# A change to a kernel

A Trainium2 kernel in Tile for eight cores. Each change is traced through the code before it is run; then its result is given, and at the end why.

## The inputs

From the reference program:

~~~python
D_MODEL = 1024
BATCH = 1
SEQ = 256
DEPTH = 1
DEC_BATCH = 1
DEC_SEQ = 1024
PAST_LEN = 256
GRID_W = 64
NA_HEADS = 8
NA_HEAD_DIM = D_MODEL // 16
NA_WIDTH = NA_HEADS * NA_HEAD_DIM
NA_KH = 8
NA_KW = 16
POOL_WINDOWS = (2, 4, 8, 16)
POOL_GROUPS = 4
POOL_WIDTH = D_MODEL // 4
POOL_GROUP_DIM = POOL_WIDTH // POOL_GROUPS
CONV_WIDTH = D_MODEL // 4
CONV_K = 31
N_BRANCH = 3
N_IN = 3 * NA_WIDTH + POOL_WIDTH + 2 * CONV_WIDTH + N_BRANCH * D_MODEL
FFN_HIDDEN = ((8 * D_MODEL + 3 * 256 - 1) // (3 * 256)) * 256
N_MOD = 6
EPS = 1e-6
NEG_INF = -1e30
kernel_name = "hybrid_na_pool_conv_prefix_dit_step"
_drawn_inputs = setup_float32
def setup_float32(seed: int = 0) -> dict:
    key = jax.random.key(0)
    ks = jax.random.split(key, 32)
    def nrm(k, shape, scale):
        return scale * jax.random.normal(k, shape, jnp.float32)
    D = D_MODEL
    kv_shape = (DEC_BATCH, DEPTH, PAST_LEN, NA_HEADS, NA_HEAD_DIM)
    return {
        "x_prompt": nrm(ks[0], (BATCH, SEQ, D), 1.0),
        "x_sample": nrm(ks[1], (DEC_BATCH, DEC_SEQ, D), 1.0),
        "cache_k": nrm(ks[2], kv_shape, 1.0),
        "cache_v": nrm(ks[3], kv_shape, 1.0),
        "c": nrm(ks[4], (DEC_BATCH, D), 1.0),
        "c_ctx": nrm(ks[5], (D,), 1.0),
        "w_mod": nrm(ks[6], (DEPTH, D, N_MOD * D), 0.5 * D ** -0.5),
        "b_mod": nrm(ks[7], (DEPTH, N_MOD * D), 0.02),
        "norm1_g": 1.0 + nrm(ks[8], (DEPTH, D), 0.05),
        "norm2_g": 1.0 + nrm(ks[9], (DEPTH, D), 0.05),
        "w_in": nrm(ks[10], (DEPTH, D, N_IN), D ** -0.5),
        "b_gate": nrm(ks[11], (DEPTH, N_BRANCH * D), 0.02),
        "rpb": nrm(ks[12], (DEPTH, NA_HEADS, 2 * NA_KH - 1, 2 * NA_KW - 1), 0.1),
        "w_oa": nrm(ks[13], (DEPTH, NA_WIDTH, D), NA_WIDTH ** -0.5),
        "w_pool": nrm(ks[14], (DEPTH, POOL_GROUPS, POOL_GROUP_DIM, POOL_GROUP_DIM), POOL_GROUP_DIM ** -0.5),
        "pool_scale": 1.0 + nrm(ks[15], (DEPTH, POOL_WIDTH), 0.05),
        "w_ob": nrm(ks[16], (DEPTH, POOL_WIDTH, D), POOL_WIDTH ** -0.5),
        "w_dw": nrm(ks[17], (DEPTH, CONV_K, CONV_WIDTH), CONV_K ** -0.5),
        "b_dw": nrm(ks[18], (DEPTH, CONV_WIDTH), 0.02),
        "conv_norm_g": 1.0 + nrm(ks[19], (DEPTH, CONV_WIDTH), 0.05),
        "conv_norm_b": nrm(ks[20], (DEPTH, CONV_WIDTH), 0.02),
        "w_oc": nrm(ks[21], (DEPTH, CONV_WIDTH, D), CONV_WIDTH ** -0.5),
        "w_out": nrm(ks[22], (DEPTH, D, D), D ** -0.5),
        "w_gu": nrm(ks[23], (DEPTH, D, 2 * FFN_HIDDEN), D ** -0.5),
        "w_down": nrm(ks[24], (DEPTH, FFN_HIDDEN, D), FFN_HIDDEN ** -0.5),
        "final_g": 1.0 + nrm(ks[25], (D,), 0.05),
    }
def setup_float32(seed=0):
    import zlib
    import numpy as np
    out = dict(_drawn_inputs(seed))
    spreads = {}
    factors = {'cache_k': 6.071,
     'cache_v': 5.044,
     'norm2_g': 3.706,
     'b_gate': 8.0,
     'rpb': 64.0,
     'pool_scale': 7.856,
     'b_dw': 8.0,
     'conv_norm_g': 8.0,
     'conv_norm_b': 33.991}
    for name, (base, spread) in spreads.items():
        noise = np.random.default_rng([zlib.crc32(name.encode()), seed]).standard_normal(out[name].shape)
        drawn = base * np.exp(spread * noise) if base else spread * noise
        out[name] = __import__('jax').numpy.asarray(drawn.astype(out[name].dtype))
    for name, factor in factors.items():
        out[name] = (out[name] * factor).astype(out[name].dtype)
    return out
def setup_inputs():
    return {k: jnp.asarray(v).astype(jnp.bfloat16) for k, v in setup_float32(0).items()}
~~~

## The kernel

This version passes the check below. Parts that the changes do not touch are left out, as marked.

~~~python
import numpy as np
from concourse import bass, mybir
from concourse.masks import make_identity
from concourse.kernels.custom_comms.mesh import (
    tile_mesh_allgather_device,
    tile_mesh_alltoall_device,
)
BF = mybir.dt.bfloat16
F32 = mybir.dt.float32
ALU = mybir.AluOpType
AF = mybir.ActivationFunctionType
# ... lines 12 to 18 stand in the diff
        "cache_k": (None, None, None, eight, None),
        "cache_v": (None, None, None, eight, None),
        "rpb": (None, eight, None, None),
    }
def _tables():
    cq = np.arange(64)[:, None]
    ck = np.arange(64)[None, :]
    st = np.clip(cq - 8, 0, 48)
# ... lines 27 to 33 left out
    for r in range(8):
        for g, w in enumerate((2, 4, 8, 16)):
# ... lines 36 to 41 left out
def kernel(tc, ins, outs):
    nc = tc.nc
    V, S, G, T = nc.vector, nc.scalar, nc.gpsimd, nc.tensor
    pid = nc.partition_id()
# ... lines 46 to 49 left out
    rpad_d = nc.dram_tensor("rpad_d", [15, 128], BF)
    xs_d = ins["x_sample"][0]
    xp_d = ins["x_prompt"][0]
    wmod = ins["w_mod"][0]
    w_in = ins["w_in"][0]
    PE = mybir.EngineType.PE
    sync_dep = mybir.DependencyInfo(mybir.DependencyClass.Sync, mybir.DependencyReason.DATA)
    with tc.tile_pool(name="c", bufs=1) as cp, \
         tc.tile_pool(name="w", bufs=NW) as wpool, \
         tc.tile_pool(name="t", bufs=2) as tp, \
         tc.tile_pool(name="ps", bufs=1, space=bass.MemoryType.PSUM) as pp, \
         tc.manual_schedule(engines={PE, mybir.EngineType.Activation, mybir.EngineType.DVE, mybir.EngineType.SP}):
        def mm():
            return pp.tile([128, 512], F32, name="mm", tag="mm", bufs=3)
        def mmb():
            return pp.tile([128, 1024], BF, name="mmb", tag="mm", bufs=3)
        def mm2():
            return pp.tile([128, 1024], F32, name="sp", tag="sp", bufs=2)
        issued = []
        def wload(src, shape, after=None):
            t = wpool.tile(shape, BF, name="wt", tag="w")
            d = nc.sync.dma_start(out=t[:], in_=src)
            if len(issued) >= 3:
                tc.add_manual_dep(d.ins, issued[-3].ins.name, sync_dep, reason="queue depth")
            if after is not None:
                tc.add_manual_dep(d.ins, after.ins.name, sync_dep, reason="exchange first")
            issued.append(d)
# ... lines 77 to 94 stand in the diff
            nc.sync.dma_start(out=xh[16 * i:16 * i + 16, :], in_=src[bass.ds(off, 16), :])
        idb = cp.tile([128, 128], BF, name="idb")
        make_identity(nc, idb[:])
        mhalf = cp.tile([128, 1], F32, name="mhalf")
        V.memset(mhalf[:], -0.5)
        epsc = cp.tile([128, 1], F32, name="epsc")
        V.memset(epsc[:], 1e-6)
        warm = cp.tile([1, 1], F32, name="warm")
        S.activation(warm[:], epsc[0:1, :], AF.Tanh)
        o256 = cp.tile([128, 128], BF, name="o256")
        V.memset(o256[:], 1.0 / 256)
        o1024 = cp.tile([128, 128], BF, name="o1024")
        V.memset(o1024[:], 1.0 / 1024)
        onef = cp.tile([128, 128], F32, name="onef")
        V.memset(onef[:], 1.0)
        wbd = cp.tile([128, 2, 128], BF, name="wbd")
        V.memset(wbd[:], 0.0)
        rp = cp.tile([15, 128], BF, name="rp")
# ... lines 113 to 134 stand in the diff
            al = cp.tile([128, 8, 2 * nb], F32, name=name + "a")
            tile_mesh_allgather_device(tc, al[:], m[:], "R p f -> S p R f", replica_groups=GROUPS, stream=name)
            return al[:].rearrange("p r (b q) -> p (r b) q", q=2), ev
# ... lines 138 to 144 stand in the diff
            n = ins[nm].shape[1] // 128
            nc.sync.dma_start(out=vr[row:row + n, :], in_=ins[nm][0].rearrange("(a p) -> a p", p=128))
            row += n
        nc.sync.dma_start(out=vr[40:102, :], in_=ins["w_dw"][0].rearrange("k (c p) -> (k c) p", p=128))
        nc.sync.dma_start(out=vr[102:110, :], in_=ins["final_g"][:].rearrange("(a p) -> a p", p=128))
        wq.append(win_tile(256 * 3))
        hm = cp.tile([128, 2], F32, name="hm")
        nc.sync.dma_start(out=hm[:], in_=hm_d[bass.ds(pid, 1), :, :].rearrange("o p c -> (o p) c"))
        nc.sync.dma_start(out=rp[:, 48:79], in_=ins["rpb"][0, 0])
        wq.append(win_tile(256 * 4))
# ... lines 155 to 157 left out
        nc.sync.dma_start(out=kcr[:], in_=ins["cache_k"][0, 0, :, 0, :].rearrange("(a p) d -> p a d", p=128))
        wq.append(win_tile(256 * 5))
        nc.sync.dma_start(out=rpad_d[:, :], in_=rp[:])
        vc = cp.tile([128, 2, 64], BF, name="vc")
        nc.sync.dma_start(out=vc[:], in_=ins["cache_v"][0, 0, :, 0, :].rearrange("(a p) d -> p a d", p=128))
        wc = {1: win_tile(1536 + 256), 2: win_tile(1536 + 512)}
        skew = bass.AP(tensor=rpad_d[:, :].tensor, offset=0, ap=[[1, 64], [128, 15], [1, 64]])
        nc.sync.dma_start(out=bb[0:64, 0:15, :], in_=skew)
        nc.sync.dma_start(out=bb[64:128, 1:16, :], in_=skew)
        wc[0] = win_tile(1536)
        wm2 = wload(wmod[:, bass.ds(pid * 512 + 2048, 256)].rearrange("(p j) n -> p j n", j=8), [128, 8, 256])
        wm3 = wload(wmod[:, bass.ds(pid * 512 + 2304, 256)].rearrange("(p j) n -> p j n", j=8), [128, 8, 256])
        for g in range(4):
            h = g % 2
            nc.sync.dma_start(out=wbd[64 * h:64 * h + 64, g // 2, 64 * h:64 * h + 64], in_=ins["w_pool"][0, g])
# ... lines 173 to 204 stand in the diff
        V.tensor_tensor(A1[:], A1[:], two(B1[:]), op=ALU.add)
        V.tensor_tensor(s1[:], a1[:, 0:8, :], two(bmt[:, 0:8]), op=ALU.add)
        for k in range(4):
            for (q, c, n) in ((0, 0, 128), (1, 128, 32)):
                a, b = (k, k + 4)
                o = k * 160 + c
                V.tensor_scalar(hT[:, a, 32 + c:32 + c + n], phs[0][:, o:o + n], A1[:, a, q:q + 1], s1[:, a, q:q + 1], op0=ALU.mult, op1=ALU.add)
                S.activation(hT[:, b, 32 + c:32 + c + n], phs[1][:, o:o + n], AF.Identity, scale=A1[:, b, q:q + 1], bias=s1[:, b, q:q + 1])
        send = cp.tile([64, 8, 480], BF, name="send", tag="send")
        def qkv(t):
# ... lines 215 to 221 stand in the diff
            for h in range(2):
                dst = send[:, h0 + h:h0 + h + 3:2, o:o + 160]
                s_ = pv2[64 * h:64 * h + 64, :, :]
                if t % 2:
                    (V.tensor_scalar_mul(dst, s_, 0.125) if t < 2 else V.tensor_copy(dst, s_))
                else:
                    (S.mul(dst, s_, 0.125) if t < 2 else S.copy(dst, s_))
        qkv(0)
        xnh = norm1(xh, 64, "h", "xnh")
        qkv(1)
        qkv(2)
        ph = mmb()
        phv = ph[:, 0:512].rearrange("p (k n) -> p k n", k=8)
        for k in range(8):
            T.transpose(phv[:, k, :], xnh[:, 128 * k:128 * k + 128], idb[0:64, 0:64])
        for i, c in enumerate((0, 16, 192, 208)):
            q = 1 - i % 2
            dst = hT[:, :, c:c + 16]
            V.tensor_tensor(dst, phv[:, :, 16 * i:16 * i + 16], A1[:, :, q:q + 1].to_broadcast((128, 8, 16)), op=ALU.mult)
            V.tensor_tensor(dst, dst, s1[:, :, q:q + 1].to_broadcast((128, 8, 16)), op=ALU.add)
# ... lines 242 to 245 left out
        pv = mmb()
        T.transpose(pv[:, 0:110], vr[:, :], idb[0:110, 0:110])
        qkv(5)
        recv = cp.tile([64, 8, 480], BF, name="recv", tag="recv")
        tile_mesh_alltoall_device(tc, recv[:], send[:], replica_groups=GROUPS, stream="qkv")
        vt = cp.tile([128, 110], F32, name="vt")
        V.tensor_copy(vt[:], pv[:, 0:110])
# ... lines 253 to 259 stand in the diff
            n = min(8, 31 - k0)
            G.tensor_tensor(dg[:, k0:k0 + n, :], idb[:].unsqueeze(1).to_broadcast((128, n, 128)),
                            vt[:, 41 + 2 * k0:40 + 2 * (k0 + n):2].unsqueeze(2).to_broadcast((128, n, 128)), op=ALU.mult)
        def proj224(w):
            ps = mm()
            o = ps[:, 0:448].rearrange("p (b n) -> p b n", b=2)
            for b in range(2):
# ... lines 267 to 273 left out
        S.activation(th[:], cg, AF.Tanh, scale=0.5)
        hw = cp.tile([128, 2, 224], BF, name="hw")
        for (a, o, n) in segs:
            V.scalar_tensor_tensor(hw[:, :, o:o + n], th[:, :, a:a + n], 1.0, ca[:, :, a:a + n], op0=ALU.add, op1=ALU.mult)
        pw = cp.tile([128, 2, 224], F32, name="pw")
        pin = proj224(wc[0])
        for (a, o, n) in segs:
            S.copy(pw[:, :, o:o + n], pin[:, :, a:a + n])
        pkv = mmb()
        for kind in range(2):
            for h in range(8):
                o = 512 * kind + 64 * h
                c = 160 * (kind + 1) + 128
                T.transpose(pkv[0:32, o:o + 64], send[:, h, c:c + 32], idb[0:64, 0:64])
        kvo = cp.tile([32, 1024], BF, name="kvo", tag="kvo")
        S.copy(kvo[:], pkv[0:32, :])
        xT = cp.tile([128, 8, 160], BF, name="xT")
        for k0 in (0, 4):
            ph = mmb()
            for k in range(k0, k0 + 4):
                o = (k - k0) * 160
                cs = slice(128 * k, 128 * k + 128)
                T.transpose(ph[:, o:o + 128], xl[:, cs], idb[:])
                T.transpose(ph[:, o + 128:o + 160], xc32[:, cs], idb[0:32, 0:32])
            S.copy(xT[:, k0:k0 + 4, :].rearrange("p k n -> p (k n)"), ph[:, 0:640])
        kcT = cp.tile([64, 256], BF, name="kcT")
        pk = mmb()
        for a in range(2):
            T.transpose(pk[0:64, 128 * a:128 * a + 128], kcr[:, a, :], idb[:])
# ... lines 303 to 305 left out
        V.tensor_tensor(bb[:], bb[:], neg[:, 0:64].unsqueeze(1).to_broadcast((128, 16, 64)), op=ALU.add)
# ... lines 307 to 310 left out
        def gate(t):
            ps = mm()
            for b in range(2):
                for k in range(8):
                    T.matmul(ps[:, 160 * b:160 * b + 160], wg[t][:, k, 128 * b:128 * b + 128], hT[:, k, 32:192], start=(k == 0), stop=(k == 7))
            for b in range(2):
                i = 2 * t + b
                S.activation(gt[:, i, :], ps[:, 160 * b:160 * b + 160], AF.Tanh, scale=0.5, bias=vt[:, 8 + i:9 + i])
        def pool_mix():
            s2 = cp.tile([128, 2, 224], F32, name="s2")
            G.tensor_tensor(s2[:, :, 0:223], pw[:, :, 0:223], pw[:, :, 1:224], op=ALU.add)
            s4 = cp.tile([128, 2, 224], F32, name="s4")
            G.tensor_tensor(s4[:, :, 0:221], s2[:, :, 0:221], s2[:, :, 2:223], op=ALU.add)
            s8 = cp.tile([128, 224], F32, name="s8")
            G.tensor_tensor(s8[:, 0:217], s4[:, 1, 0:217], s4[:, 1, 4:221], op=ALU.add)
            s16 = cp.tile([128, 224], F32, name="s16")
            G.tensor_tensor(s16[:, 0:209], s8[:, 0:209], s8[:, 8:217], op=ALU.add)
            po_ = cp.tile([128, 2, 160], F32, name="po_")
            for (o, n, c) in ((16, 128, 0), (176, 32, 128)):
                for g, w in enumerate((2, 4, 8, 16)):
                    ph = slice(64 * (g % 2), 64 * (g % 2) + 64)
                    i = o - w // 2
                    s_ = (s2[ph, 0, i:i + n], s4[ph, 0, i:i + n], s8[ph, i:i + n], s16[ph, i:i + n])[g]
                    G.tensor_tensor(po_[ph, g // 2, c:c + n], s_, rc[ph, g // 2, c:c + n], op=ALU.mult)
            pl = cp.tile([128, 2, 160], BF, name="pl")
            for (o, n, c) in ((16, 128, 0), (176, 32, 128)):
                G.tensor_tensor(pl[:, :, c:c + n], po_[:, :, c:c + n], pw[:, :, o:o + n], op=ALU.subtract)
            return pl
        acc = cp.tile([128, 2, 192], F32, name="acc")
        def conv0(ks):
            for k in ks:
                if k == 0:
                    V.tensor_scalar(acc[:, 0, :], hw[:, 0, 1:193], vt[:, 40:41], vt[:, 32:33], op0=ALU.mult, op1=ALU.add)
                else:
                    V.scalar_tensor_tensor(acc[:, 0, :], hw[:, 0, k + 1:k + 193], vt[:, 40 + 2 * k:41 + 2 * k], acc[:, 0, :], op0=ALU.mult, op1=ALU.add)
        def conv1():
            ps = mm()
            for k in range(31):
                T.matmul(ps[:, 0:192], dg[:, k, :], hw[:, 1, k + 1:k + 193], start=(k == 0), stop=(k == 30))
# ... lines 350 to 357 stand in the diff
        vcx = cp.tile([64, 3, 256], BF, name="vcx")
        for i in range(3):
            V.tensor_copy(vcx[:, i, :].rearrange("p (r n) -> p r n", r=8), recv[:, :, 160 * i + 128:160 * i + 160])
        pvv = mmb()
        for r in range(8):
            T.transpose(pvv[:, 64 * r:64 * r + 64], recv[:, r, 320:448], idb[0:64, 0:64])
        for a in range(2):
            T.transpose(pvv[:, 512 + 64 * a:576 + 64 * a], vcx[:, 2, 128 * a:128 * a + 128], idb[0:64, 0:64])
        V.tensor_copy(vtok[:].rearrange("p b d -> p (b d)"), pvv[:, 0:640])
        osend = cp.tile([128, 8, 64], BF, name="osend")
        csend = cp.tile([32, 8, 64], BF, name="csend")
        def scores(r):
            sp = mm2()
            if r < 8:
# ... lines 372 to 375 left out
                bias = bb[:, 2 * j0 - 2 * r + 7:2 * j0 - 2 * r + 15, :] if edge else bbi[:, 0:8, :]
                T.matmul(sp[:, 0:512], q, recv[:, j0:j0 + 4, 160:288], start=True, stop=False)
                T.matmul(sp[:, 0:512], flip[:], bias.rearrange("p a b -> p (a b)"), start=False, stop=True)
# ... lines 379 to 384 left out
                if not edge:
                    kb.append((512, vtok[0:64, j0 + 4, :], 64))
# ... lines 387 to 392 left out
            mx = tp.tile([128, 1], F32, name="mx")
            V.tensor_reduce(mx[:], sp[:, 0:n], axis=AX.X, op=ALU.max, negate=True)
            p = tp.tile([128, 832], BF, name="p")
            sm = tp.tile([128, 1], F32, name="sm", bufs=3)
            S.activation(p[:, 0:n], sp[:, 0:n], AF.Exp, bias=mx[:], accum_out=sm[:])
            return r, p, sm, kb
        def turn(st):
            r, p, sm, kb = st
            pt = pp.tile([128, 8, 128], BF, name="pt", tag="pt")
# ... lines 402 to 412 left out
        def weigh(st):
# ... lines 414 to 421 left out
            else:
                for i in range(4):
                    ps_ = slice(32 * i, 32 * i + 32)
                    V.tensor_scalar_mul(csend[:, 4 * (r - 8) + i, :], po[ps_, 0:64], ri[ps_, :])
        zb = cp.tile([128, 2, 160], BF, name="zb")
        def pool_out():
            ps = mm()
            for b in range(2):
                T.matmul(ps[:, 160 * b:160 * b + 160], wbd[:, b, :], pl[:, b, :], start=True, stop=True)
            for b in range(2):
                S.mul(zb[:, b, :], ps[:, 160 * b:160 * b + 160], vt[:, 38 + b:39 + b])
# ... lines 433 to 435 left out
        def conv_mean():
            pmean = mm()
            S.copy(hb[:, :, 0:128], acc[:, :, 0:128])
            S.copy(hb[:, :, 128:160], acc[:, :, 160:192])
            for b in range(2):
                T.matmul(pmean[:, 0:160], o256[:], hb[:, b, :], start=(b == 0), stop=(b == 1))
            for (a, c, n) in ((0, 0, 128), (160, 128, 32)):
                V.tensor_tensor(xc[:, :, c:c + n], acc[:, :, a:a + n], pmean[:, c:c + n].unsqueeze(1).to_broadcast((128, 2, n)), op=ALU.subtract)
            S.activation(xq[:], xc[:], AF.Square)
        dl = cp.tile([128, 128], F32, name="dl")
        dc = cp.tile([32, 32], F32, name="dc")
        def conv_var():
            pvar = mm()
# ... lines 449 to 451 left out
            for (q, n, d) in ((0, 128, dl), (1, 32, dc)):
                v = cp.tile([n, 1], F32, name=f"cv{q}")
                V.tensor_scalar(v[:], pvar[0:n, q:q + 1], 1e-6, None, op0=ALU.add)
                r = cp.tile([n, 1], F32, name=f"cr{q}")
                G.tensor_tensor(r[:], v[:], mhalf[0:n, :], op=ALU.pow)
                V.tensor_scalar_mul(d[:], idb[0:n, 0:n], r[:])
        sc = cp.tile([128, 2, 160], BF, name="sc")
        def conv_out():
            prv = mm()
            T.matmul(prv[:, 0:128], onef[:], dl[:], start=True, stop=True)
            T.matmul(prv[:, 128:160], onef[0:32, :], dc[:], start=True, stop=True)
            yn = cp.tile([128, 2, 160], F32, name="yn")
            tn = cp.tile([128, 2, 160], F32, name="tn")
            V.tensor_tensor(xc[:], xc[:], prv[:, 0:160].unsqueeze(1).to_broadcast((128, 2, 160)), op=ALU.mult)
            for b in range(2):
# ... lines 467 to 472 stand in the diff
        for i, r in enumerate(order):
            nxt = scores(order[i + 1]) if i < 9 else None
# ... lines 475 to 583 stand in the diff
            for (w, o) in ws:
# ... lines 585 to 619 stand in the diff
                ps = mm()
                pv_ = ps[:, 0:4 * n].rearrange("p (m n) -> p m n", m=4)
                for m in range(4):
                    for k in range(22):
                        T.matmul(pv_[:, m, :], wd[k // 2][:, k % 2, 512 * h + 128 * m:512 * h + 128 * m + 128], gu[:, k, c:c + n], start=(k == 0), stop=(k == 21))
                ms = slice(4 * h, 4 * h + 4)
                for m in range(4):
                    V.scalar_tensor_tensor(xo[:, 4 * h + m, c:c + n], pv_[:, m, :], g2[:, 4 * h + m, q:q + 1], xm[:, 4 * h + m, c:c + n], op0=ALU.mult, op1=ALU.add)
                S.activation(xsq[:, ms, c:c + n], xo[:, ms, c:c + n], AF.Square)
# ... lines 629 to 640 stand in the diff
                for m in range(4):
                    T.transpose(pt[0:n, 128 * m:128 * m + 128], xg[:, 4 * h + m, c:c + n], idb[:])
                if h:
# ... lines 644 to 653 stand in the diff
        down(2)
        last(1)
        last(2)
~~~

## The check

Each version is built for the chip and then run in the instruction-level simulator with its race detector on. The run must end, and the outputs must be finite and agree with the reference within bounds. A version can fail by a data race, a semaphore race, a deadlock, NaN or inf, wrong values, a read of memory that it has not written, or a refusal by the build. The simulator fills memory that was never written with NaN and refuses most reads of bytes that still belong to an earlier tile. Tile gives a tile its slot at its first write; tiles of one tag take their slots in the order in which the code first writes them, while other ready work may be reordered; a deadlock over slots is found when the kernel is built.

## Change 1, to the kernel above

~~~diff
--- before.py
+++ after.py
@@ -12,7 +12,7 @@
 AX = mybir.AxisListType
 GROUPS = [list(range(8))]
 NEG = -1e30
-NW = 17
+NW = 26
 def input_shard_spec():
     eight = ("core_a", "core_b", "hbm")
     return {
@@ -77,18 +77,18 @@
             return t
         def win_tile(c0, after=None):
             return wload(w_in[:, c0:c0 + 256].rearrange("(k p) n -> p k n", p=128), [128, 8, 256], after)
-        cT = cp.tile([128, 8, 2], BF, name="cT")
-        S.dma_start(out=cT[:, :, 0], in_=ins["c"][0].rearrange("(p j) -> p j", j=8))
-        S.dma_start(out=cT[:, :, 1], in_=ins["c_ctx"][:].rearrange("(p j) -> p j", j=8))
-        wm1 = wload(wmod[:, bass.ds(pid * 256, 256)].rearrange("(p j) n -> p j n", j=8), [128, 8, 256])
-        vra = cp.tile([56, 128], BF, name="vra")
-        S.dma_start(out=vra[0:8, :], in_=ins["norm1_g"][0].rearrange("(a p) -> a p", p=128))
-        S.dma_start(out=vra[8:56, :], in_=ins["b_mod"][0].rearrange("(a p) -> a p", p=128))
+        cT = cp.tile([128, 2, 8], BF, name="cT")
+        S.dma_start(out=cT[:, 0, :], in_=ins["c"][0].rearrange("(p j) -> p j", j=8))
+        S.dma_start(out=cT[:, 1, :], in_=ins["c_ctx"][:].rearrange("(p j) -> p j", j=8))
         xl = cp.tile([128, 1024], BF, name="xl")
         nc.sync.dma_start(out=xl[:], in_=xs_d[bass.ds(pid * 128, 128), :])
         xc32 = cp.tile([32, 1024], BF, name="xc32")
         nc.sync.dma_start(out=xc32[:], in_=xp_d[bass.ds(pid * 32, 32), :])
-        wq = [win_tile(256 * i) for i in range(2)]
+        wm1 = wload(wmod[:, bass.ds(pid * 256, 256)].rearrange("(p j) n -> p j n", j=8), [128, 8, 256])
+        vra = cp.tile([56, 128], BF, name="vra")
+        nc.sync.dma_start(out=vra[0:8, :], in_=ins["norm1_g"][0].rearrange("(a p) -> a p", p=128))
+        nc.sync.dma_start(out=vra[8:56, :], in_=ins["b_mod"][0].rearrange("(a p) -> a p", p=128))
+        wq = [win_tile(0)]
         xh = cp.tile([64, 1024], BF, name="xh")
         for i, (src, off) in enumerate(((xp_d, (pid * 32 + 240) % 256), (xs_d, (pid * 128 + 1008) % 1024),
                                         (xp_d, (pid * 32 + 32) % 256), (xs_d, (pid * 128 + 128) % 1024))):
@@ -113,22 +113,31 @@
         V.memset(rp[:], 0.0)
         bb = cp.tile([128, 16, 64], BF, name="bb")
         V.memset(bb[:], 0.0)
-        cth = cp.tile([128, 8, 2], F32, name="cth")
+        cth = cp.tile([128, 2, 8], F32, name="cth")
         S.activation(cth[:], cT[:], AF.Tanh, scale=0.5)
-        sT = cp.tile([128, 8, 2], BF, name="sT")
+        sT = cp.tile([128, 2, 8], BF, name="sT")
         V.scalar_tensor_tensor(sT[:], cth[:], 1.0, cT[:], op0=ALU.add, op1=ALU.mult)
-        pva = mmb()
-        T.transpose(pva[:, 0:56], vra[:, :], idb[0:56, 0:56])
-        vta = cp.tile([128, 56], F32, name="vta")
-        V.tensor_copy(vta[:], pva[:, 0:56])
-        bmt = vta[:, 8:56]
-        B1 = cp.tile([128, 8], F32, name="B1")
-        V.scalar_tensor_tensor(B1[:], bmt[:, 8:16], 1.0, vta[:, 0:8], op0=ALU.add, op1=ALU.mult)
+        def heat(n):
+            w_ = pp.tile([128, 8, 128], BF, name="heat", tag="pt")
+            for i in range(n):
+                T.transpose(w_[:, i % 8, :], idb[:], idb[:])
+        heat(32)
+        junk = cp.tile([128, 1024], BF, name="junk")
+        def norm1(src, n, nm, tag):
+            ss = cp.tile([n, 1], F32, name="ss" + nm)
+            S.activation(junk[0:n, :], src[:], AF.Square, accum_out=ss[:])
+            V.tensor_scalar(ss[:], ss[:], 1.0 / 1024, 1e-6, op0=ALU.mult, op1=ALU.add)
+            r = cp.tile([n, 1], F32, name="rs" + nm)
+            G.tensor_tensor(r[:], ss[:], mhalf[0:n, :], op=ALU.pow)
+            dst = cp.tile([n, 1024], BF, name="n" + nm, tag=tag)
+            V.tensor_scalar_mul(dst[:], src[:], r[:, 0:1])
+            return dst
+        xn = norm1(xl, 128, "l", "xn")
         def modcols(wts, nb, name):
             ps = mm()
             for b in range(nb):
                 for j in range(8):
-                    T.matmul(ps[:, 2 * b:2 * b + 2], wts[b // 2][:, j, 128 * (b % 2):128 * (b % 2) + 128], sT[:, j, :],
+                    T.matmul(ps[:, 2 * b:2 * b + 2], wts[b // 2][:, j, 128 * (b % 2):128 * (b % 2) + 128], sT[:, :, j],
                              start=(j == 0), stop=(j == 7))
             m = cp.tile([128, 2 * nb], F32, name=name)
             ev = V.tensor_scalar_mul(m[:], ps[:, 0:2 * nb], 0.5)
@@ -138,7 +147,16 @@
         def two(v):
             return v.unsqueeze(2).to_broadcast((128, v.shape[1], 2))
         a1, ev1 = modcols([wm1], 2, "m1")
-        wq.append(win_tile(256 * 2, ev1))
+        xnc = norm1(xc32, 32, "c", "xnc")
+        pva = mmb()
+        T.transpose(pva[:, 0:56], vra[:, :], idb[0:56, 0:56])
+        vta = cp.tile([128, 56], F32, name="vta")
+        V.tensor_copy(vta[:], pva[:, 0:56])
+        bmt = vta[:, 8:56]
+        B1 = cp.tile([128, 8], F32, name="B1")
+        V.scalar_tensor_tensor(B1[:], bmt[:, 8:16], 1.0, vta[:, 0:8], op0=ALU.add, op1=ALU.mult)
+        wq.append(win_tile(256 * 1, ev1))
+        wq.append(win_tile(256 * 2))
         vr = cp.tile([110, 128], BF, name="vr")
         row = 0
         for nm in ("norm2_g", "b_gate", "b_dw", "conv_norm_g", "conv_norm_b", "pool_scale"):
@@ -173,32 +191,24 @@
         rc = cp.tile([128, 2, 160], F32, name="rc")
         nc.sync.dma_start(out=rc[:], in_=rc_d[bass.ds(pid, 1), :, :, :].rearrange("o p c t -> (o p) c t"))
         gorder = [4, 5, 6, 7, 8, 9, 10, 11, 0, 1, 2, 3]
-        wg = {t: win_tile(2304 + 256 * t) for t in gorder}
-        junk = cp.tile([128, 1024], BF, name="junk")
-        def norm1(src, n, nm, tag):
-            ss = cp.tile([n, 1], F32, name="ss" + nm)
-            S.activation(junk[0:n, :], src[:], AF.Square, accum_out=ss[:])
-            V.tensor_scalar(ss[:], ss[:], 1.0 / 1024, 1e-6, op0=ALU.mult, op1=ALU.add)
-            r = cp.tile([n, 1], F32, name="rs" + nm)
-            G.tensor_tensor(r[:], ss[:], mhalf[0:n, :], op=ALU.pow)
-            dst = cp.tile([n, 1024], BF, name="n" + nm, tag=tag)
-            V.tensor_scalar_mul(dst[:], src[:], r[:, 0:1])
-            return dst
-        xn = norm1(xl, 128, "l", "xn")
-        xnc = norm1(xc32, 32, "c", "xnc")
+        wg = {t: win_tile(2304 + 256 * t) for t in gorder[:8]}
+        wob = wload(ins["w_ob"][0].rearrange("(k p) n -> p k n", p=128), [128, 2, 1024])
+        woc = wload(ins["w_oc"][0].rearrange("(k p) n -> p k n", p=128), [128, 2, 1024])
+        for t in gorder[8:]:
+            wg[t] = win_tile(2304 + 256 * t)
+        woa = [wload(ins["w_oa"][0][256 * i:256 * i + 256, :].rearrange("(k p) n -> p k n", p=128), [128, 2, 1024]) for i in range(2)]
+        wo = [wload(ins["w_out"][0][:, 256 * t:256 * t + 256].rearrange("(k p) n -> p k n", p=128), [128, 8, 256]) for t in range(4)]
         hT = cp.tile([128, 8, 224], BF, name="hT")
         phs = []
         for k0 in (0, 4):
             ph = mmb()
             phs.append(ph)
             for k in range(k0, k0 + 4):
-                o = (k - k0) * 160
-                cs = slice(128 * k, 128 * k + 128)
-                T.transpose(ph[:, o:o + 128], xn[:, cs], idb[:])
-                T.transpose(ph[:, o + 128:o + 160], xnc[:, cs], idb[0:32, 0:32])
-        wps = pp.tile([128, 8, 128], BF, name="wps", tag="pt")
-        for i in range(16):
-            T.transpose(wps[:, i % 8, :], idb[:], idb[:])
+                T.transpose(ph[:, (k - k0) * 160:(k - k0) * 160 + 128], xn[:, 128 * k:128 * k + 128], idb[:])
+        for k in range(8):
+            o = k % 4 * 160 + 128
+            T.transpose(phs[k // 4][:, o:o + 32], xnc[:, 128 * k:128 * k + 128], idb[0:32, 0:32])
+        heat(16)
         s1 = cp.tile([128, 8, 2], F32, name="s1")
         A1 = cp.tile([128, 8, 2], F32, name="A1")
         V.tensor_tensor(A1[:], a1[:, 8:16, :], two(vta[:, 0:8]), op=ALU.mult)
@@ -215,7 +225,7 @@
             ps = mm()
             pv2 = ps[:, 0:320].rearrange("p (b n) -> p b n", b=2)
             for b in range(2):
-                for k in range(8):
+                for k in (0, 4, 1, 5, 2, 6, 3, 7):
                     T.matmul(pv2[:, b, :], wq[t][:, k, 128 * b:128 * b + 128], hT[:, k, 32:192], start=(k == 0), stop=(k == 7))
             h0 = 4 * (t % 2)
             o = 160 * (t // 2)
@@ -253,7 +263,7 @@
         V.tensor_scalar_mul(vt[:, 8:32], vt[:, 8:32], 0.5)
         V.tensor_scalar_mul(vt[:, 34:38], vt[:, 34:38], 0.5)
         V.tensor_scalar_mul(vt[:, 40:102], vt[:, 40:102], 0.5)
-        arena = cp.tile([128, 8192], BF, name="arena", tag="gat1")
+        arena = cp.tile([128, 8192], BF, name="arena")
         dg = arena[:, 0:3968].rearrange("p (k n) -> p k n", k=31)
         gt = arena[:, 4096:7936].rearrange("p (k n) -> p k n", k=24)
         for k0 in range(0, 31, 8):
@@ -350,8 +360,8 @@
             S.activation(acc[:, 1, :], ps[:, 0:192], AF.Identity, bias=vt[:, 33:34])
         pl = pool_mix()
         a2, _ = modcols([wm2, wm3], 4, "m2")
-        kva = cp.tile([32, 8, 1024], BF, name="kva", tag="gat0")
-        tile_mesh_allgather_device(tc, kva[:], kvo[:], "R p f -> S p R f", replica_groups=GROUPS, stream="kv")
+        kva = nc.dram_tensor("kva_d", [8, 32, 1024], BF)
+        tile_mesh_allgather_device(tc, kva[:, :, :].rearrange("r p f -> p r f"), kvo[:], "R p f -> S p R f", replica_groups=GROUPS, stream="kv")
         gate(gorder[0])
         conv0(range(0, 4))
         vtok = cp.tile([128, 10, 64], BF, name="vtok")
@@ -467,6 +477,35 @@
                 V.tensor_scalar(yn[:, b, :], xc[:, b, :], vt[:, 34 + b:35 + b], vt[:, 36 + b:37 + b], op0=ALU.mult, op1=ALU.add)
             S.activation(tn[:], yn[:], AF.Tanh)
             V.scalar_tensor_tensor(sc[:], tn[:], 1.0, yn[:], op0=ALU.add, op1=ALU.mult)
+        tbc = cp.tile([128, 8, 160], BF, name="tbc")
+        def pair(ps):
+            return ps[:, 0:320].rearrange("p (m n) -> p m n", m=2)
+        def side(b, m0):
+            w, y = ((wob, zb), (woc, sc))[b]
+            ps = mm()
+            for m in (m0, m0 + 1):
+                for k in range(2):
+                    T.matmul(pair(ps)[:, m - m0, :], w[:, k, 128 * m:128 * m + 128], y[:, k, :], start=(k == 0), stop=(k == 1))
+            g_ = gt[:, 8 + 8 * b + m0:10 + 8 * b + m0, :]
+            if b == 0:
+                V.scalar_tensor_tensor(tbc[:, m0:m0 + 2, :], g_, 1.0, pair(ps), op0=ALU.add, op1=ALU.mult)
+            else:
+                t3 = tp.tile([128, 2, 160], BF, name="t3", bufs=2)
+                V.scalar_tensor_tensor(t3[:], g_, 1.0, pair(ps), op0=ALU.add, op1=ALU.mult)
+                V.tensor_tensor(tbc[:, m0:m0 + 2, :], tbc[:, m0:m0 + 2, :], t3[:], op=ALU.add)
+        hg1 = cp.tile([128, 8, 2], F32, name="hg1")
+        s2_ = cp.tile([128, 8, 2], F32, name="s2_")
+        A2 = cp.tile([128, 8, 2], F32, name="A2")
+        g2 = cp.tile([128, 8, 2], F32, name="g2")
+        def mod2():
+            V.tensor_tensor(hg1[:], a2[:, 0:8, :], two(bmt[:, 16:24]), op=ALU.add)
+            V.tensor_tensor(s2_[:], a2[:, 8:16, :], two(bmt[:, 24:32]), op=ALU.add)
+            V.tensor_tensor(A2[:], a2[:, 16:24, :], two(bmt[:, 32:40]), op=ALU.add)
+            V.tensor_tensor(g2[:], a2[:, 24:32, :], two(bmt[:, 40:48]), op=ALU.add)
+            V.tensor_scalar_mul(hg1[:], hg1[:], 0.5)
+            V.scalar_tensor_tensor(A2[:], A2[:], 1.0, two(vt[:, 0:8]), op0=ALU.add, op1=ALU.mult)
+        yrec = cp.tile([128, 8, 64], BF, name="yrec")
+        crec = cp.tile([32, 8, 64], BF, name="crec")
         order = [8, 9, 0, 1, 2, 3, 4, 5, 6, 7]
         st = scores(order[0])
         prev = None
@@ -475,109 +514,103 @@
             conv0(range(4 * i + 4, min(31, 4 * i + 8)))
             if i == 3:
                 conv1()
+            if i == 4:
+                mod2()
             if i == 5:
                 pool_out()
+            gate(gorder[i + 1])
+            if i == 7:
+                conv_mean()
             if i == 8:
-                conv_mean()
-            gate(gorder[i + 1])
-            if i == 9:
                 conv_var()
+            if i in (7, 8):
+                side(0, 4 * (i - 7))
+                side(0, 4 * (i - 7) + 2)
             if prev is not None:
                 weigh(prev)
+            if i == 2:
+                tile_mesh_alltoall_device(tc, crec[:], csend[:], replica_groups=GROUPS, stream="oc")
             prev = turn(st)
             st = nxt
+        conv_out()
         gate(gorder[11])
         weigh(prev)
-        yrec = cp.tile([128, 8, 64], BF, name="yrec")
         tile_mesh_alltoall_device(tc, yrec[:], osend[:], replica_groups=GROUPS, stream="o")
-        crec = cp.tile([32, 8, 64], BF, name="crec")
-        tile_mesh_alltoall_device(tc, crec[:], csend[:], replica_groups=GROUPS, stream="oc")
-        conv_out()
-        wob = wload(ins["w_ob"][0].rearrange("(k p) n -> p k n", p=128), [128, 2, 1024])
-        woc = wload(ins["w_oc"][0].rearrange("(k p) n -> p k n", p=128), [128, 2, 1024])
-        woa = [wload(ins["w_oa"][0][256 * i:256 * i + 256, :].rearrange("(k p) n -> p k n", p=128), [128, 2, 1024]) for i in range(2)]
-        wo = [wload(ins["w_out"][0][:, 256 * t:256 * t + 256].rearrange("(k p) n -> p k n", p=128), [128, 8, 256]) for t in range(4)]
-        hg1 = cp.tile([128, 8, 2], F32, name="hg1")
-        V.tensor_tensor(hg1[:], a2[:, 0:8, :], two(bmt[:, 16:24]), op=ALU.add)
-        V.tensor_scalar_mul(hg1[:], hg1[:], 0.5)
-        s2_ = cp.tile([128, 8, 2], F32, name="s2_")
-        V.tensor_tensor(s2_[:], a2[:, 8:16, :], two(bmt[:, 24:32]), op=ALU.add)
-        A2 = cp.tile([128, 8, 2], F32, name="A2")
-        V.tensor_tensor(A2[:], a2[:, 16:24, :], two(bmt[:, 32:40]), op=ALU.add)
-        V.scalar_tensor_tensor(A2[:], A2[:], 1.0, two(vt[:, 0:8]), op0=ALU.add, op1=ALU.mult)
-        g2 = cp.tile([128, 8, 2], F32, name="g2")
-        V.tensor_tensor(g2[:], a2[:, 24:32, :], two(bmt[:, 40:48]), op=ALU.add)
+        for m0 in range(0, 8, 2):
+            side(1, m0)
+        chunks = ((0, 0, 64), (0, 64, 64), (1, 128, 32))
+        heat(24)
+        yT = cp.tile([128, 4, 160], BF, name="yT")
+        for k0 in (0, 2):
+            py = mmb()
+            pyv = py[:, 0:320].rearrange("p (k n) -> p k n", k=2)
+            for k in (k0, k0 + 1):
+                T.transpose(pyv[:, k - k0, 128:160], crec[:, 2 * k:2 * k + 2, :].rearrange("p h d -> p (h d)"), idb[0:32, 0:32])
+                T.transpose(pyv[:, k - k0, 0:128], yrec[:, 2 * k:2 * k + 2, :].rearrange("p h d -> p (h d)"), idb[:])
+            if k0:
+                S.copy(yT[:, k0:k0 + 2, :], pyv)
+            else:
+                V.tensor_copy(yT[:, k0:k0 + 2, :], pyv)
         mg = cp.tile([128, 8, 160], BF, name="mg", tag="mg")
-        tbc = cp.tile([128, 8, 160], F32, name="tbc", tag="tbc")
-        def pair(ps):
-            return ps[:, 0:320].rearrange("p (m n) -> p m n", m=2)
-        for b, (w, y) in enumerate(((wob, zb), (woc, sc))):
-            for m0 in range(0, 8, 2):
-                ps = mm()
-                for m in (m0, m0 + 1):
-                    for k in range(2):
-                        T.matmul(pair(ps)[:, m - m0, :], w[:, k, 128 * m:128 * m + 128], y[:, k, :], start=(k == 0), stop=(k == 1))
-                if b == 0:
-                    V.scalar_tensor_tensor(tbc[:, m0:m0 + 2, :], gt[:, 8 + m0:10 + m0, :], 1.0, pair(ps), op0=ALU.add, op1=ALU.mult)
-                else:
-                    t3 = tp.tile([128, 2, 160], F32, name="t3", bufs=2)
-                    V.scalar_tensor_tensor(t3[:], gt[:, 16 + m0:18 + m0, :], 1.0, pair(ps), op0=ALU.add, op1=ALU.mult)
-                    G.tensor_tensor(tbc[:, m0:m0 + 2, :], tbc[:, m0:m0 + 2, :], t3[:], op=ALU.add)
-        yT = cp.tile([128, 4, 160], BF, name="yT")
-        py = mmb()
-        pyv = py[:, 0:640].rearrange("p (k n) -> p k n", k=4)
-        for k in range(4):
-            T.transpose(pyv[:, k, 0:128], yrec[:, 2 * k:2 * k + 2, :].rearrange("p h d -> p (h d)"), idb[:])
-            T.transpose(pyv[:, k, 128:160], crec[:, 2 * k:2 * k + 2, :].rearrange("p h d -> p (h d)"), idb[0:32, 0:32])
-        S.copy(yT[:], pyv)
-        for m0 in range(0, 8, 2):
-            ps = mm()
-            for m in (m0, m0 + 1):
+        for (q, c, n) in chunks:
+            ps = mm()
+            pv_ = ps[:, 0:8 * n].rearrange("p (m n) -> p m n", m=8)
+            for m in range(8):
                 for k in range(4):
-                    T.matmul(pair(ps)[:, m - m0, :], woa[k // 2][:, k % 2, 128 * m:128 * m + 128], yT[:, k, :], start=(k == 0), stop=(k == 3))
-            ta = tp.tile([128, 2, 160], F32, name="ta", bufs=2)
-            V.scalar_tensor_tensor(ta[:], gt[:, m0:m0 + 2, :], 1.0, pair(ps), op0=ALU.add, op1=ALU.mult)
-            (V if m0 % 4 else G).tensor_tensor(mg[:, m0:m0 + 2, :], ta[:], tbc[:, m0:m0 + 2, :], op=ALU.add)
+                    T.matmul(pv_[:, m, :], woa[k // 2][:, k % 2, 128 * m:128 * m + 128], yT[:, k, c:c + n], start=(k == 0), stop=(k == 3))
+            ta = tp.tile([128, 8, 64], BF, name="ta", bufs=2)
+            V.scalar_tensor_tensor(ta[:, :, 0:n], gt[:, 0:8, c:c + n], 1.0, pv_, op0=ALU.add, op1=ALU.mult)
+            V.tensor_tensor(mg[:, :, c:c + n], ta[:, :, 0:n], tbc[:, :, c:c + n], op=ALU.add)
         xm = cp.tile([128, 8, 160], F32, name="xm")
         xsq = cp.tile([128, 8, 160], BF, name="xsq", tag="send")
-        h2 = cp.tile([128, 8, 160], BF, name="h2", tag="tbc")
-        r2 = cp.tile([128, 160], F32, name="r2")
-        dl2 = cp.tile([1, 1], F32, name="dl2")
-        def wout(ps, o, m, c, n):
-            for k in range(8):
-                T.matmul(ps[:, o:o + n], wo[m // 2][:, k, 128 * (m % 2):128 * (m % 2) + 128], mg[:, k, c:c + n], start=(k == 0), stop=(k == 7))
-        def sumsq(c, n):
-            pq = mm()
+        h2 = cp.tile([128, 8, 160], BF, name="h2")
+        def wout(ci, h):
+            q, c, n = chunks[ci]
+            ps = mm()
+            for m in range(4 * h, 4 * h + 4):
+                for k in range(8):
+                    T.matmul(ps[:, n * (m % 4):n * (m % 4) + n], wo[m // 2][:, k, 128 * (m % 2):128 * (m % 2) + 128], mg[:, k, c:c + n], start=(k == 0), stop=(k == 7))
+            for m in range(4 * h, 4 * h + 4):
+                V.scalar_tensor_tensor(xm[:, m, c:c + n], ps[:, n * (m % 4):n * (m % 4) + n], hg1[:, m, q:q + 1], xT[:, m, c:c + n], op0=ALU.mult, op1=ALU.add)
+            S.activation(xsq[:, 4 * h:4 * h + 4, c:c + n], xm[:, 4 * h:4 * h + 4, c:c + n], AF.Square)
+        def rstd(ci, nm):
+            q, c, n = chunks[ci]
+            pss = mm()
             for m in range(8):
-                T.matmul(pq[:, 0:n], o1024[:], xsq[:, m, c:c + n], start=(m == 0), stop=(m == 7))
-            lv = tp.tile([128, n], F32, name="lv")
-            S.activation(lv[:], pq[:, 0:n], AF.Ln, bias=epsc[:])
-            S.activation(r2[:, c:c + n], lv[:], AF.Exp, scale=-0.5)
-        for t in range(4):
-            ps = mm()
-            for m in (2 * t, 2 * t + 1):
-                wout(ps, 128 * (m % 2), m, 0, 128)
-            for m in (2 * t, 2 * t + 1):
-                V.scalar_tensor_tensor(xm[:, m, 0:128], ps[:, 128 * (m % 2):128 * (m % 2) + 128], hg1[:, m, 0:1], xT[:, m, 0:128], op0=ALU.mult, op1=ALU.add)
-            S.activation(xsq[:, 2 * t:2 * t + 2, 0:128], xm[:, 2 * t:2 * t + 2, 0:128], AF.Square)
-            if t == 0:
-                S.activation(dl2[:], xsq[0:1, 0, 0:1], AF.Ln, bias=epsc[0:1, :])
-        ps = mm()
-        for m in range(8):
-            wout(ps, 32 * m, m, 128, 32)
-            if m == 4:
-                sumsq(0, 128)
-        xmc = xm[:, :, 128:160]
-        V.tensor_tensor(xmc, ps[:, 0:256].rearrange("p (m n) -> p m n", m=8), hg1[:, :, 1:2].to_broadcast((128, 8, 32)), op=ALU.mult)
-        V.tensor_tensor(xmc, xmc, xT[:, :, 128:160], op=ALU.add)
-        S.activation(xsq[:, :, 128:160], xmc, AF.Square)
-        for m in range(8):
-            xr = tp.tile([128, 128], F32, name="xr", bufs=4)
-            V.tensor_tensor(xr[:], xm[:, m, 0:128], r2[:, 0:128], op=ALU.mult)
-            if m % 4 == 3:
-                V.tensor_scalar(h2[:, m, 0:128], xr[:], A2[:, m, 0:1], s2_[:, m, 0:1], op0=ALU.mult, op1=ALU.add)
-            else:
-                S.activation(h2[:, m, 0:128], xr[:], AF.Identity, scale=A2[:, m, 0:1], bias=s2_[:, m, 0:1])
+                T.matmul(pss[0:n, 0:1], xsq[:, m, c:c + n], o1024[:, 0:1], start=(m == 0), stop=(m == 7))
+            v = cp.tile([n, 1], F32, name=f"{nm}v{ci}")
+            V.tensor_scalar(v[:], pss[0:n, 0:1], 1e-6, None, op0=ALU.add)
+            r = cp.tile([n, 1], F32, name=f"{nm}r{ci}")
+            G.tensor_tensor(r[:], v[:], mhalf[0:n, :], op=ALU.pow)
+            return r
+        def sumsq(ci):
+            q, c, n = chunks[ci]
+            r = rstd(ci, "n2")
+            d = cp.tile([n, n], F32, name=f"n2d{ci}")
+            V.tensor_scalar_mul(d[:], idb[0:n, 0:n], r[:])
+            return d
+        def norm2(ci, d):
+            q, c, n = chunks[ci]
+            pr = mm()
+            T.matmul(pr[:, 0:n], onef[0:n, :], d[:], start=True, stop=True)
+            for h in range(2):
+                ms = slice(4 * h, 4 * h + 4)
+                xr = tp.tile([128, 4, 64], F32, name="xr", bufs=2)
+                V.tensor_tensor(xr[:, :, 0:n], xm[:, ms, c:c + n], pr[:, 0:n].unsqueeze(1).to_broadcast((128, 4, n)), op=ALU.mult)
+                for m in range(4 * h, 4 * h + 4):
+                    if m % 2:
+                        V.tensor_scalar(h2[:, m, c:c + n], xr[:, m % 4, 0:n], A2[:, m, q:q + 1], s2_[:, m, q:q + 1], op0=ALU.mult, op1=ALU.add)
+                    else:
+                        S.activation(h2[:, m, c:c + n], xr[:, m % 4, 0:n], AF.Identity, scale=A2[:, m, q:q + 1], bias=s2_[:, m, q:q + 1])
+        wout(0, 0)
+        wout(0, 1)
+        wout(1, 0)
+        d0 = sumsq(0)
+        wout(1, 1)
+        wout(2, 0)
+        norm2(0, d0)
+        d1 = sumsq(1)
+        wout(2, 1)
         gu = cp.tile([128, 22, 160], BF, name="gu", tag="recv")
         wgu = ins["w_gu"][0]
         def ffn_mm(pab, ws, c, n):
@@ -585,35 +618,43 @@
                 for b in range(2):
                     for k in range(8):
                         T.matmul(pab[:, o + 160 * b + c:o + 160 * b + c + n], w[:, k, 128 * b:128 * b + 128], h2[:, k, c:c + n], start=(k == 0), stop=(k == 7))
+        def glu(t, pab):
+            sl = tp.tile([128, 320], F32, name="sl")
+            S.activation(sl[:], pab[:, 0:320], AF.Silu)
+            V.tensor_tensor(gu[:, 2 * t:2 * t + 2, :].rearrange("p b n -> p (b n)"), sl[:], pab[:, 512:832], op=ALU.mult)
         for t in range(11):
             wa = wload(wgu[:, 256 * t:256 * t + 256].rearrange("(k p) n -> p k n", p=128), [128, 8, 256])
             wb = wload(wgu[:, 2816 + 256 * t:2816 + 256 * t + 256].rearrange("(k p) n -> p k n", p=128), [128, 8, 256])
+            if t == 0:
+                first = (wa, wb)
+                continue
             pab = mm2()
-            if t == 0:
-                ffn_mm(pab, ((wa, 0),), 0, 128)
-                sumsq(128, 32)
-                xrc = tp.tile([128, 8, 32], F32, name="xrc", bufs=1)
-                V.tensor_tensor(xrc[:], xmc, r2[:, 128:160].unsqueeze(1).to_broadcast((128, 8, 32)), op=ALU.mult)
-                V.tensor_tensor(xrc[:], xrc[:], A2[:, :, 1:2].to_broadcast((128, 8, 32)), op=ALU.mult)
-                V.tensor_tensor(h2[:, :, 128:160], xrc[:], s2_[:, :, 1:2].to_broadcast((128, 8, 32)), op=ALU.add)
-                ffn_mm(pab, ((wb, 512),), 0, 128)
-                ffn_mm(pab, ((wa, 0), (wb, 512)), 128, 32)
+            ws = ((wa, 0), (wb, 512))
+            if t == 1:
+                pab0 = mm2()
+                ws0 = ((first[0], 0), (first[1], 512))
+                ffn_mm(pab0, ws0[:1], 0, 64)
+                norm2(1, d1)
+                ffn_mm(pab0, ws0[1:], 0, 64)
+                d2 = sumsq(2)
+                ffn_mm(pab, ws, 0, 64)
+                norm2(2, d2)
+                for (c, n) in ((64, 64), (128, 32)):
+                    ffn_mm(pab0, ws0, c, n)
+                    if c == 128:
+                        glu(0, pab0)
+                    ffn_mm(pab, ws, c, n)
             else:
-                ffn_mm(pab, ((wa, 0), (wb, 512)), 0, 160)
-            sl = tp.tile([128, 320], F32, name="sl")
-            S.activation(sl[:], pab[:, 0:320], AF.Silu)
-            V.tensor_tensor(gu[:, 2 * t:2 * t + 2, :].rearrange("p b n -> p (b n)"), sl[:], pab[:, 512:832], op=ALU.mult)
+                ffn_mm(pab, ws, 0, 160)
+            glu(t, pab)
             if t == 2:
                 for kind in range(2):
                     nc.sync.dma_start(
-                        out=outs[2 + kind][0, 0].rearrange("(r p) h d -> p r (h d)", p=32),
+                        out=outs[2 + kind][0, 0].rearrange("(r p) h d -> r p (h d)", p=32),
                         in_=kva[:, :, 512 * kind:512 * kind + 512])
-        S.activation(dl2[:], gu[0:1, 21, 0:1], AF.Square)
-        S.activation(dl2[:], dl2[:], AF.Ln, bias=epsc[0:1, :])
         wd = [wload(ins["w_down"][0][256 * i:256 * i + 256, :].rearrange("(k p) n -> p k n", p=128), [128, 2, 1024]) for i in range(11)]
         xo = cp.tile([128, 8, 160], BF, name="xo", tag="mg")
         xg = cp.tile([128, 8, 160], BF, name="xg", tag="xT")
-        chunks = ((0, 0, 64), (0, 64, 64), (1, 128, 32))
         def down(ci):
             q, c, n = chunks[ci]
             for h in range(2):
@@ -629,12 +670,7 @@
                 V.tensor_tensor(xg[:, ms, c:c + n], xo[:, ms, c:c + n], vt[:, 102 + 4 * h:106 + 4 * h].unsqueeze(2).to_broadcast((128, 4, n)), op=ALU.mult)
         def last(ci):
             q, c, n = chunks[ci]
-            pss = mm()
-            for m in range(8):
-                T.matmul(pss[0:n, 0:1], xsq[:, m, c:c + n], o1024[:, 0:1], start=(m == 0), stop=(m == 7))
-            ss = cp.tile([n, 1], F32, name=f"ss{ci}")
-            S.activation(ss[:], pss[0:n, 0:1], AF.Ln, bias=epsc[0:n, :])
-            S.activation(ss[:], ss[:], AF.Exp, scale=-0.5)
+            ss = rstd(ci, "n3")
             yo = cp.tile([n, 1024], BF, name=f"yo{ci}", tag=("xn", "xnh", "kvo")[ci])
             for h in range(2):
                 pt = pp.tile([128, 2048], BF, name="ptl", tag="sp", bufs=2)
@@ -644,10 +680,10 @@
                     S.mul(yo[:, 512:1024], pt[0:n, 0:512], ss[:, 0:1])
                 else:
                     V.tensor_scalar_mul(yo[:, 0:512], pt[0:n, 0:512], ss[:, 0:1])
-            ya = cp.tile([n, 8, 1024], BF, name=f"ya{ci}", tag=f"gat{ci % 2}")
-            tile_mesh_allgather_device(tc, ya[:], yo[:], "R p f -> S p R f", replica_groups=GROUPS, stream=f"y{ci}")
-            od = outs[1][0].rearrange("(r a p) d -> a p r d", a=2, p=64)[ci] if q == 0 else outs[0][0].rearrange("(r p) d -> p r d", p=n)
-            nc.sync.dma_start(out=od, in_=ya[:])
+            ya = nc.dram_tensor(f"ya{ci}_d", [8, n, 1024], BF)
+            tile_mesh_allgather_device(tc, ya[:, :, :].rearrange("r p f -> p r f"), yo[:], "R p f -> S p R f", replica_groups=GROUPS, stream=f"y{ci}")
+            od = outs[1][0].rearrange("(r a p) d -> a r p d", a=2, p=64)[ci] if q == 0 else outs[0][0].rearrange("(r p) d -> r p d", p=n)
+            nc.sync.dma_start(out=od, in_=ya[:, :, :])
         down(0)
         down(1)
         last(0)
~~~

### Trace

1. Hunks in order.
 - `NW` 17 to 26: slots of tag "w", 4096 bytes each.
 - `cT` becomes [128,2,8]; `vra` moves to the sync queue; `wq` starts with one tile.
 - `cth`/`sT` relaid, `heat` added on tag "pt" (PSUM), `norm1` moved up, `sT[:, :, j]`.
 - `pva`/`vta`/`B1` moved behind `modcols`; the `ev1` dependency goes to `win_tile(256 * 1, ev1)`.
 - `wob`, `woc`, `woa`, `wo` loads moved early; `phs` transposes reordered.
 - `qkv` k order; `arena` loses tag "gat1"; `kva` becomes DRAM.
 - `side`, `mod2`, `tbc` (now BF), `yrec`, `crec` moved before the loop; loop order changed.
 - Merge, `wout`, `rstd`, `norm2` by chunk; `h2` loses tag "tbc".
 - FFN start with `pab0`; `ya` in DRAM; `last` uses `rstd`.

2. Relayout: does every reader of `cT` follow? `cth` and `sT` are both [128,2,8], and the matmul takes `sT[:, :, j]`, two elements with step 8, giving `ps[:, 2*b:2*b+2]`. Column 0 is c and column 1 is c_ctx, as before. Holds.

3. Early order: can the sync queue block itself on `ev1`? `ev1` needs wm1, `sT`, and in the V stream the `norm1(xl)` operations. These need xl (sync, earlier), cT (scalar queue), `mhalf` and the Pool `pow`. None is behind `win_tile(256, ev1)`. `vra` is also issued earlier. No cycle. `vta` is written before `A1[:] = a1 * two(vta[:, 0:8])`, and `bmt` before `s1`.

4. PSUM budget: "mm" has 3 slots of 2 KiB (3 banks), "sp" 2 slots of 4 KiB (4 banks), "pt" 1 bank: 8 banks, unchanged. `heat` uses [128,8,128] BF = 2 KiB, and its `w_` is never read, so its slot frees after its last transpose. `phs[0]`, `phs[1]` hold two "mm" slots, and `ps` of m1 and `pva` are free once V evacuates them. No slot cycle.

5. `qkv` order (0,4,1,5,2,6,3,7): `start` is on k=0, which is issued first, and `stop` on k=7, issued last. The Trainium skill says a first matmul clears the bits of its whole bank and quadrants; group b=0 is finished before b=1 starts, so nothing partial is lost. The same sequential grouping holds in `wout` (m by m), the `woa` chunk loop (8*64 = 512 fp32, one bank) and `ffn_mm`.

6. Loop: first trip i=0 has `prev` None and turns row 8; i=1 weighs 8; i=2 weighs 9, and only then `tile_mesh_alltoall_device(tc, crec[:], csend[:]...)`. All eight csend columns are written. At i=6 `conv0(range(28, 31))` ends the acc half, `conv1` ran at i=3, so `conv_mean` at i=7 has its data. `side(0, ...)` at i=7,8 needs gt 8..15, that is gates t=4..7, issued by i=2, and `zb` from i=5. `side(1, ...)` needs gates 8..11, issued by i=6, and `sc` from `conv_out()`. All written first. `mod2` at i=4 reads `a2`, produced before the loop.

7. FFN: `pab` is requested before `pab0`, but the first write goes to `pab0`. Two "sp" slots hold both; `glu(0, pab0)` is in the code before `glu(t, pab)`, and the third `mm2` waits for the former. `ffn_mm(pab0, ws0, 64, 64)` reads h2 columns 64..127, written by `norm2(1, d1)` earlier. `d2 = sumsq(2)` follows `wout(2, 1)`. Sound.

8. Weight ring: printed loads before the FFN are wm1, six wq, three wc, wm2, wm3, twelve wg, wob, woc, two woa, four wo: 32. Load 27 (`woa[0]`) takes the slot of wm1, long consumed; the consumers of the first six are all in the qkv phase. No wait on something behind it in the sync queue.

9. DRAM gathers: `kva[:, :, 512*kind:...]` is [8,32,512] against "(r p) h d -> r p (h d)" with p=32, the same shape. `ya` [8,n,1024] matches "a r p d" at [ci]. Whether the helper takes a DRAM destination stands in no printed line.

10. SBUF space: does the growth fit? The Trainium skill gives 224 KiB active per partition and about 208 KiB usable after the 16 KiB descriptor scratch, 212992 bytes. The change adds 9*4096 = 36864, frees one 16384 ("gat0"; `arena` keeps its 16384) and a few KiB of tp and `r2`: net about +17 KiB. The printed tiles are added up.
 - "w": 26*4096 = 106496.
 - cT, xl, xc32, vra, xh, idb, three one-column constants: 6784.
 - o256, o1024, onef, wbd: 1536. rp, bb, cth, sT: 2400.
 - junk, six statistics, xn, xnc, xnh: 8384. m1, m1a, m2, m2a, vta, B1: 704.
 - vr, hm, kcr, vc, rc: 2080. hT, s1, A1: 3712. send, recv: 15360. vt: 448. arena: 16384.
 - hw, pw: 2688. kvo, xT, kcT: 5120. s2, s4, s8, s16, po_, pl: 7296. acc: 1536.
 - vtok, vcx, osend, csend: 4864. zb: 640. dl, dc and four small: 768. sc, yn, tn: 3200.
 - tbc: 2560. hg1, s2_, A2, g2: 256. yrec, crec: 2048. yT, mg, xm, h2: 11520. n2/n3 columns and diagonals: 1024.
 - Pool "t": mx 64, p 3328, sm 96, t3 1280, ta 2048, xr 2048, sl 2560 = 11424.
 The "c" lines come to 101312; 101312 + 11424 + 106496 = 219232 bytes.

11. Against 212992 this is 6240 bytes too many, before th, hb, xc, xq, neg, flip, bbi and the copy tile of `turn`, whose allocations are not printed. Small tiles do not help: fewer partitions still reserve the bytes on all 128.

12. Does the same sum refute the passing code? Take away 36864, add gat0 16384 and the old r2, t3, ta, lv, xrc, dl2 and ss differences less the new n2/n3 tiles, about 3600: about 202350, under 212992 with some 10 KiB for the unprinted tiles. The count agrees with the passing code and not with the changed one. Could slots be shared between tags? Without `offset=`, only tiles of the same tag share, and the tags used are counted once (send/xsq, recv/gu, mg/xo, xT/xg, xn/xnh/kvo with yo).

13. Weighing: order, slots, shapes and PSUM groups hold wherever printed. The space sum exceeds the usable partition, and an allocation failure would come at build, before any schedule. The reserve is given only as about 16 KiB; against the full 224 KiB (229376) the total would about fit, and that is the residual doubt. The forecast is that the build refuses the kernel for lack of SBUF.

Verdict before the run: the build refuses it (chance of passing: 35 in 100).

### Result

The version was refused by the build.

~~~text
ValueError: Not enough space for pool "w" with 104 kb per partition, max_allocated=0 in MemoryType.SB. There was 102.53125 kb per partition left
Pool allocated at kernel.py:68
~~~

## Trying a fix

Steps 10 and 11 found this fault: `NW = 26` slots of 4096 bytes are the message's 104 kb for pool "w", against 102.53125 kb left. The repair must also leave room for pool "t" if that is placed after "w", so 25 slots may not be enough.

~~~diff
--- before.py
+++ after.py
@@ -13,5 +13,5 @@
 GROUPS = [list(range(8))]
 NEG = -1e30
-NW = 26
+NW = 21
 def input_shard_spec():
     eight = ("core_a", "core_b", "hbm")
~~~

Pool "w" falls to 84 kb, leaving 18.53 kb; pool "t" prints about 11.2 kb, and the tiles of `turn` and `weigh` likely add about 4. The new risk is the ring: loads 22 to 32 now wait for loads 1 to 11, the last being `wm2`, read by `modcols` before the loop. No printed reader on that path needs a later sync load. The 11 `wd` tiles fit. Faults hidden until now, such as the DRAM gathers, weigh most. Chance of passing: 77 in 100.

The patched version passed the check.

The run confirms that 21 slots let the build place pools "w" and "t", and that the ring and the DRAM gathers hold in the simulator; the patched version was not run on a chip. The patch cures the fault by asking for less memory. It gives up five of the nine added slots, so loads 22 to 26 now wait for a slot. The 4 kb for `turn` and `weigh` rested partly on left-out lines; whether 22 slots fit is untested.

## Why change 1 failed

The rule that decides the case is capacity: each slot of a pool is reserved for as long as the pool is open, here for the whole kernel body, so `bufs` times the slot size must fit beside the other pools of the partition. It comes from the build's space message. Before the change, `NW = 17` asked for only 69632 bytes of "w", which protected these lines although "gat0" still took 16384.

On a chip. The build refuses this version, so no program exists and nothing reaches a chip.

The trace in hindsight. Steps 10 and 11 decided it; their sum of printed tiles holds on a recount. Its excess of 6240 bytes covers all three pools, while the build's shortfall of 1504 bytes concerns pool "w" against what was left then, so the two figures do not conflict.

One side remark is false. Step 8 says "the consumers of the first six are all in the qkv phase", but the first six loads include wm1, which `modcols([wm1], 2, "m1")` reads.

The refusal bears out the forecast against step 13's doubt about the full 224 KiB, though the message does not state the usable size. The patched version keeps the DRAM gathers, so step 9's doubt is settled for the simulator. Step 11 leans on tiles not printed, but only as an addition to a sum already over the limit.

To carry over. When a change raises the slot count of a weight pool, multiply the added slots by the slot bytes and set that against the room still unused plus what other tags really free. Do the sum against about 208 KiB usable per partition, not the 224 KiB active.
